# A change to a kernel

A Trainium2 kernel in raw Bass. Each change is traced through the code before it is run; then its result is given, and at the end why.

## The inputs

From the reference program:

~~~python
D_MODEL = 1024
BATCH = 1
SEQ = 512
DEPTH = 2
MIX_WIDTH = D_MODEL
A_WIDTH = MIX_WIDTH // 2
B_WIDTH = MIX_WIDTH - A_WIDTH
A_HEADS = 4
A_V_HEAD = A_WIDTH // A_HEADS
A_QK_HEAD = A_V_HEAD // 2
B_HEAD = 64
B_Q_HEADS = B_WIDTH // B_HEAD
B_KV_HEADS = 2
B_REP = B_Q_HEADS // B_KV_HEADS
GRID_W = 64
ROPE_THETA = 10000.0
NUM_BUCKETS = 32
MAX_DISTANCE = 128
Q_BLOCK = 128
EPS = 1e-6
SPLIT_SIZES = [A_WIDTH, A_WIDTH, A_WIDTH, A_WIDTH,
               B_WIDTH, B_KV_HEADS * B_HEAD, B_KV_HEADS * B_HEAD, B_WIDTH]
IN_COLS = sum(SPLIT_SIZES)
SPLIT_POINTS = [int(v) for v in np.cumsum(SPLIT_SIZES)[:-1]]
N_META = 16
BLOCK = 128
A_HEADS_2 = 8
A_HEAD_DIM = 64
IDX_HEADS = 8
IDX_DIM = 64
TOPK_MAX = 256
N_BUCKETS = 32
B_HEADS = 4
B_QK_DIM = 128
B_V_DIM = 256
ROPE_BASE = 10000.0
C_HEADS = 16
C_HEAD_DIM = 64
D_FF = 2816
CONV_WIDTH = 3
A_Q = A_HEADS_2 * A_HEAD_DIM
A_IQ = IDX_HEADS * IDX_DIM
B_QK = B_HEADS * B_QK_DIM
B_V = B_HEADS * B_V_DIM
EVEN_OUT = A_Q + B_V
def setup_inputs(seed=0):
    out = dict(first_inputs(seed))
    for name, value in second_inputs(seed + 1).items():
        if name != "x":
            out[name + "_2"] = value
    return out
def setup_inputs(seed=0):
    import zlib
    import numpy as np
    out = dict(_drawn_inputs(seed))
    spreads = {}
    factors = {'q_norm_g': 7.156,
     'k_norm_g': 6.982,
     'even_gn_gain_2': 3.692,
     'ffn_conv_b_2': 8.0,
     'rel_bias_2': 3.351}
    for name, (base, spread) in spreads.items():
        noise = np.random.default_rng([zlib.crc32(name.encode()), seed]).standard_normal(out[name].shape)
        drawn = base * np.exp(spread * noise) if base else spread * noise
        out[name] = __import__('jax').numpy.asarray(drawn.astype(out[name].dtype))
    for name, factor in factors.items():
        out[name] = (out[name] * factor).astype(out[name].dtype)
    return out
~~~

## The kernel

This version passes the check below. Parts that the changes do not touch are left out, as marked.

~~~python
import math
from contextlib import ExitStack
import numpy as np
import concourse.bass as bass
from concourse import mybir
F32 = mybir.dt.float32
F32R = mybir.dt.float32r
ACT = mybir.ActivationFunctionType
ALU = mybir.AluOpType
AX = mybir.AxisListType
P = 128
D = 1024
KD = D // P
SEQ = 512
NB1 = SEQ // P
META = 16
TOK = META + SEQ
NB2 = -(-TOK // P)
PAD = NB2 * P
# ... lines 20 to 22 left out
A_HEADS, A_DV, A_DQK = 4, 128, 64
B_HEADS, B_KV, B_D = 8, 2, 64
# ... lines 25 to 32 left out
R_HEADS, R_DK, R_DV = 4, 128, 256
WIDE2 = PAD
TABLE2 = PAD + P
S_HEADS = 16
D_FF = 2816
FF_CHUNKS = D_FF // P
FF_HALF = FF_CHUNKS // 2
# ... lines 40 to 47 left out
        self.sem, self.base = sem, COUNT_START
    def at(self, n):
        return self.base + n
def tables():
# ... lines 52 to 76 left out
    before = (n[:, None] < n[None, :]).astype(f)
# ... lines 78 to 85 left out
def open_core(nc, ctx, dram):
# ... lines 87 to 92 left out
    def sb(name, shape, dt=F32, side=None, into=ctx):
        return into.enter_context(nc.sbuf_tensor(own(name), shape, dt, side=side))
    def ps(name, shape, into=ctx):
        return into.enter_context(nc.psum_tensor(own(name), shape, F32))
# ... lines 97 to 100 left out
    c.sb, c.ps, c.count = sb, ps, count
    c.hT = sb("hT", [P, KD, TOK])
    c.square = sb("square", [P, 7, P])
    c.eye, c.may_see, c.rank_mask, c.logit_mask, c.before, c.from_key_on, c.flip = (
        c.square[:, i, :] for i in range(7))
    c.ones = sb("ones", [P, P])
# ... lines 107 to 110 left out
    c.hi = [sb(f"panel_hi{j}", [P, PANEL], F32R) for j in range(2)]
# ... lines 112 to 119 left out
    c.act_step = count("act_step")
# ... lines 121 to 123 left out
    c.squared = count("squared")
    c.normed = count("normed")
    c.norm_hi = count("norm_hi")
    c.norm_used = count("norm_used")
    c.staged_hi = count("staged_hi")
    c.staged_lo = count("staged_lo")
    c.scores_ready = count("scores_ready")
    c.logits_made = count("logits_made")
    c.exp_made = count("exp_made")
    c.weights_made = count("weights_made")
    c.turned = count("turned")
    c.turned_out = count("turned_out")
    c.mixed = count("mixed")
    c.mix_out = count("mix_out")
    c.ramped = count("ramped")
    c.masked = count("masked")
    c.dve_passed = count("dve_passed")
    c.pool_passed = count("pool_passed")
    c.later_made = count("later_made")
# ... lines 143 to 148 left out
def hold(eng, passed):
    eng.sem_inc(passed.sem, 1)
# ... lines 151 to 163 left out
    def __init__(self, chunks, cols, segments, dmas=1):
        self.chunks, self.cols, self.segments, self.dmas = chunks, cols, segments, dmas
# ... lines 166 to 168 left out
    for out, src in seg.load(panel_view(c.raw[slot], product), i):
        sp.dma_start(out, src).then_inc(c.landed[slot].sem, 16)
def product_stage(c, product, acts, split, ring, next_product, solo=False, pool_part=None):
# ... lines 172 to 182 left out
    with ExitStack() as stage:
# ... lines 184 to 198 left out
        def make_hi(act, n, p, slot, first=False):
# ... lines 200 to 215 left out
        with nc.Block() as block:
            @block.sync
            def _(sp):
                for n, s in enumerate(segs):
# ... lines 220 to 224 left out
                    begin = 1 if n == 0 else 0
# ... lines 226 to 291 left out
                def _(pool):
                    pool_part(pool)
# ... lines 294 to 325 left out
            def _(pool):
                pool.memset(c.ones[:], 1.0).then_inc(c.pool_step.sem, 1)
                pool.memset(c.eps[:], EPS).then_inc(c.pool_step.sem, 1)
# ... lines 329 to 373 left out
    parts = [(u, min(u + 512, table)) for u in range(0, table, 512)]
    steps = [(h, u, min(u + 448, width)) for h in range(heads) for u in range(0, width, 448)]
    with ExitStack() as stage:
        rows = c.sb("bias_rows", [BUCKETS, heads], into=stage)
# ... lines 378 to 383 left out
            def _(sp):
                sp.dma_start(rows[:], d[name]).then_inc(c.load_done.sem, 16)
                sp.dma_start(hot[:], d[hot_name]).then_inc(c.load_done.sem, 16)
                sp.wait_ge(c.act_step.sem, c.act_step.at(len(parts)))
                sp.dma_start(scratch, line[:]).then_inc(c.load_done.sem, 16)
                sp.wait_ge(c.load_done.sem, c.load_done.at(48))
                sp.dma_start(flipped[:], reversed_rows).then_inc(c.load_done.sem, 16)
            @block.tensor
            def _(pe):
                pe.wait_ge(c.load_done.sem, c.load_done.at(32))
                for n, (u, v) in enumerate(parts):
                    pe.matmul(psum[n % 2][0:heads, 0:v - u], rows[:], hot[:, u:v], start=True, stop=True).then_inc(c.pe_step.sem, 1)
                pe.wait_ge(c.load_done.sem, c.load_done.at(64))
                for n, (h, u, v) in enumerate(steps):
                    pe.wait_ge(c.act_step.sem, c.act_step.at(max(len(parts) + n - 1, len(parts))))
                    pe.matmul(psum[n % 2][:, 0:v - u], c.flip, flipped[:, h, u:v], start=True, stop=True).then_inc(c.pe_step.sem, 1)
            @block.scalar
            def _(act):
                for n, (u, v) in enumerate(parts):
                    act.wait_ge(c.pe_step.sem, c.pe_step.at(n + 1))
                    act.activation(line[:, u:v], psum[n % 2][0:heads, 0:v - u], ACT.Copy, scale=8.0).then_inc(c.act_step.sem, 1)
                for n, (h, u, v) in enumerate(steps):
                    act.wait_ge(c.pe_step.sem, c.pe_step.at(len(parts) + n + 1))
                    act.activation(sliding[:, h, u:v], psum[n % 2][:, 0:v - u], ACT.Copy).then_inc(c.act_step.sem, 1)
# ... lines 408 to 410 left out
def norm_stage(c, src, tokens, gain, parts=None, add_to=None, plain=None):
    nc = c.nc
    tiles = -(-tokens // P)
    with ExitStack() as stage:
        squares = [c.sb(f"squares{j}", [P, PAD], into=stage) for j in range(2)]
        normed = [c.sb(f"normed{j}", [P, TOK], into=stage) for j in range(2)]
# ... lines 417 to 419 left out
        sums = c.ps("sums", [P, 512], stage)
        spread = c.ps("spread", [P, 1024], stage)
        with nc.Block() as block:
# ... lines 423 to 437 left out
            def _(pe):
                for k in range(KD):
                    pe.wait_ge(c.squared.sem, c.squared.at(k + 1))
# ... lines 441 to 450 left out
            def _(dve):
                chain = Chain(dve, c.dve_step)
                dve.wait_ge(c.act_step.sem, c.act_step.at(1))
# ... lines 454 to 457 left out
                for k in range(KD):
                    out = plain[:, k, :] if plain is not None else normed[k % 2][:, 0:tokens]
                    if k >= 2 and plain is None:
                        dve.wait_ge(c.norm_used.sem, c.norm_used.at(k - 1))
                    dve.scalar_tensor_tensor(out=out, in0=src[:, k, :], scalar=c.gains[:, gain, k:k + 1],
                                             in1=spread[:, 0:tokens], op0=ALU.mult, op1=ALU.mult).then_inc(c.normed.sem, 1)
            @block.gpsimd
            def _(pool):
# ... lines 466 to 468 left out
                for k in range(KD):
                    if parts:
                        pool.wait_ge(c.norm_hi.sem, c.norm_hi.at(k + 1))
                        pool.tensor_tensor(parts[1][:, k, 0:tokens], normed[k % 2][:, 0:tokens],
                                           parts[0][:, k, 0:tokens].bitcast(F32), ALU.subtract).then_inc(c.norm_used.sem, 1)
                    elif add_to is not None:
                        pool.wait_ge(c.normed.sem, c.normed.at(k + 1))
                        pool.tensor_tensor(add_to[:, k, :], add_to[:, k, :], normed[k % 2][:, 0:tokens],
                                           ALU.add).then_inc(c.norm_used.sem, 1)
# ... lines 478 to 484 left out
        def _(pool):
            for t in tiles:
                pool.memset(t, 0.0).then_inc(c.pool_step.sem, 1)
            pool.wait_ge(c.pool_step.sem, c.pool_step.at(len(tiles)))
    c.pool_step.base += len(tiles)
def turn_stage(c, src, chunks, tiles, rows_of_last, plain=None, parts=None, scale=None):
    nc = c.nc
    tokens = (tiles - 1) * P + rows_of_last
    with ExitStack() as stage:
        psum = [c.ps(f"turn{j}", [P, 1024], stage) for j in range(3)]
        with nc.Block() as block:
            @block.tensor
            def _(pe):
                for k in range(chunks):
                    if k >= 3:
                        pe.wait_ge(c.turned_out.sem, c.turned_out.at(k - 2))
                    for t in range(tiles):
                        rows = rows_of_last if t == tiles - 1 else P
                        done = pe.transpose(psum[k % 3][:, t * P:t * P + rows], src(t, k)[0:rows, :], c.eye[0:rows, 0:rows])
                    done.then_inc(c.turned.sem, 1)
            @block.scalar
            def _(act):
                for k in range(chunks):
                    act.wait_ge(c.turned.sem, c.turned.at(k + 1))
                    if parts:
                        act.activation(parts[0][:, k, 0:tokens], psum[k % 3][:, 0:tokens], ACT.Copy).then_inc(c.act_step.sem, 1)
                    else:
                        act.activation(plain(k), psum[k % 3][:, 0:tokens], ACT.Copy, scale=scale(k)).then_inc(c.turned_out.sem, 1)
            if parts:
                @block.vector
                def _(dve):
                    for k in range(chunks):
                        dve.wait_ge(c.act_step.sem, c.act_step.at(k + 1))
                        dve.tensor_tensor(parts[1][:, k, 0:tokens], psum[k % 3][:, 0:tokens],
                                          parts[0][:, k, 0:tokens].bitcast(F32), ALU.subtract).then_inc(c.turned_out.sem, 1)
    c.turned.base += chunks
# ... lines 521 to 526 stand in the diff
    with ExitStack() as stage:
        rows = [c.sb(f"out_rows{j}", [P, D], into=stage) for j in range(2)]
        psum = [c.ps(f"turn{j}", [P, 512], stage) for j in range(4)]
        with nc.Block() as block:
            @block.tensor
            def _(pe):
                for n in range(2 * NB1):
                    b, half = divmod(n, 2)
                    if n >= 4:
                        pe.wait_ge(c.turned_out.sem, c.turned_out.at(n - 3))
                    for k in range(4):
                        done = pe.transpose(psum[n % 4][:, k * P:(k + 1) * P], fn[:, 4 * half + k, b * P:(b + 1) * P], c.eye)
                    done.then_inc(c.turned.sem, 1)
            @block.scalar
            def _(act):
                for n in range(2 * NB1):
                    b, half = divmod(n, 2)
                    if b >= 2:
                        act.wait_ge(c.stored[b % 2].sem, c.stored[b % 2].at(16 * (b // 2)))
                    act.wait_ge(c.turned.sem, c.turned.at(n + 1))
                    act.activation(rows[b % 2][:, half * 512:(half + 1) * 512], psum[n % 4][:], ACT.Copy).then_inc(c.turned_out.sem, 1)
            @block.sync
            def _(sp):
                for b in range(NB1):
                    sp.wait_ge(c.turned_out.sem, c.turned_out.at(2 * b + 2))
                    sp.dma_start(out[0, b * P:(b + 1) * P, :], rows[b % 2][:]).then_inc(c.stored[b % 2].sem, 16)
                for slot in range(2):
                    sp.wait_ge(c.stored[slot].sem, c.stored[slot].at(16 * (NB1 // 2)))
    c.turned.base += 2 * NB1
# ... lines 556 to 558 left out
def softmax_stage(c, kind, pairs, blocks, extent, q_of, k_of, v_of, y_of, d_v, bias=None, mask=None, neg_lam=None):
# ... lines 560 to 572 left out
    with ExitStack() as stage:
        q_hi, q_lo, k_hi, k_lo = head_slots(c, width)
# ... lines 575 to 587 left out
        scores = [c.ps(f"scores{j}", [P, 512 if one_bank else 1024], stage) for j in range(s_ring)]
        turned = [c.ps(f"turned{j}", [P, 512 if one_bank else 1024], stage) for j in range(t_ring)]
        mixed = [c.ps(f"mixed{j}", [P, 512], stage) for j in range(2)]
# ... lines 591 to 596 left out
        with nc.Block() as block:
            @block.scalar
            def _(act):
                def stage_high(i, j):
                    act.wait_ge(c.scores_ready.sem, c.scores_ready.at(M * i))
                    act.activation(q_hi[j][:, 0:wide], q_of(i, j), ACT.Copy).then_inc(c.staged_hi.sem, 1)
                    act.activation(k_hi[j][:, 0:wide], k_of(i, j), ACT.Copy).then_inc(c.staged_hi.sem, 1)
# ... lines 604 to 671 left out
            def _(pe):
                def score(i, n):
# ... lines 674 to 689 left out
                def turn(i, n):
                    x = extent(units[n][1])
                    if diff:
                        pe.wait_ge(c.weights_made.sem, c.weights_made.at(U * i + n + 1))
                        src = weights[n % 2]
                    else:
                        pe.wait_ge(c.exp_made.sem, c.exp_made.at(U * i + n + 1))
                        src = e[n % e_ring]
# ... lines 698 to 792 left out
    rows = weight.rearrange("(k p) n -> p k n", p=P)
# ... lines 794 to 809 left out
    into = Product(KD, 256, [Segment(4, columns(weight_in, 0, 256), T_tiles(), take_qk),
                             Segment(8, columns(weight_in, 1024, 256), N_tiles(NB1), take_rows),
                             Segment(1, columns(weight_in, 3072, 256), N_tiles(NB1), take_rows_tail)])
# ... lines 813 to 826 left out
            def _(sp):
                sp.dma_start(vectors[:], c.dram["diff_lambda"][layer:layer + 1]).then_inc(c.load_done.sem, 16)
# ... lines 829 to 841 left out
            def _(act):
                act.wait_ge(c.dve_step.sem, c.dve_step.at(2))
                act.activation(powers[:], dots[:], ACT.Exp).then_inc(c.act_step.sem, 1)
            @block.tensor
            def _(pe):
                pe.wait_ge(c.dve_step.sem, c.dve_step.at(4))
                pe.matmul(psum[:, 0:1], c.ones[0:1, :], value[:], start=True, stop=True).then_inc(c.pe_step.sem, 1)
# ... lines 849 to 855 left out
def rope_stage(c, layer, rows, turned):
# ... lines 857 to 859 left out
    with ExitStack() as stage:
# ... lines 861 to 863 left out
        sums = c.sb("rope_sums", [P, NB1, heads], into=stage)
        root = c.sb("rope_root", [P, NB1, heads], into=stage)
        rstd = c.sb("rope_rstd", [P, NB1, heads], into=stage)
        parts = [[c.sb(f"rope_part{n}{j}", [P, heads, B_D // 2], into=stage) for n in range(4)] for j in range(2)]
        with nc.Block() as block:
            @block.sync
            def _(sp):
                sp.dma_start(gains[:, 0:B_HEADS, :], repeated(c.dram["q_norm_g"][layer], B_HEADS)).then_inc(c.load_done.sem, 16)
                sp.dma_start(gains[:, B_HEADS:heads, :], repeated(c.dram["k_norm_g"][layer], B_KV)).then_inc(c.load_done.sem, 16)
                sp.dma_start(angles[:], c.dram["c_axial"].rearrange("(b p) (a n) -> p b a n", p=P, a=2)).then_inc(c.load_done.sem, 16)
# ... lines 874 to 888 left out
            def _(act):
                act.wait_ge(c.squared.sem, c.squared.at(NB1))
                act.activation(root[:], sums[:], ACT.Sqrt, scale=1.0 / B_D, bias=c.eps[:]).then_inc(c.act_step.sem, 1)
            @block.vector
            def _(dve):
# ... lines 894 to 901 left out
                for b in range(NB1):
                    x = rows[:, b, qk].rearrange("p (h n) -> p h n", h=heads)
                    by = rstd[:, b, :].unsqueeze(2).to_broadcast([P, heads, B_D])
# ... lines 905 to 919 left out
def gate_first_stage(c, layer, lam_init, rows, y):
    nc = c.nc
    with ExitStack() as stage:
        gain = c.sb("subln_gain", [P, A_HEADS, A_DV], into=stage)
        squares = [c.sb(f"subln_squares{j}", [P, A_HEADS * A_DV], into=stage) for j in range(2)]
        sums = c.sb("subln_sums", [P, NB1, A_HEADS], into=stage)
# ... lines 926 to 930 left out
            def _(sp):
                sp.dma_start(gain[:], repeated(c.dram["diff_subln_g"][layer], A_HEADS)).then_inc(c.load_done.sem, 16)
            @block.scalar
            def _(act):
                for b in range(NB1):
                    act.activation(rows[:, b, AG:AG + half], rows[:, b, AG:AG + half], ACT.Silu).then_inc(c.gate_silu.sem, 1)
                    act.activation(rows[:, b, BG:BG + half], rows[:, b, BG:BG + half], ACT.Silu).then_inc(c.gate_silu.sem, 1)
                act.wait_ge(c.squared.sem, c.squared.at(NB1))
                act.activation(root[:], sums[:], ACT.Sqrt, scale=1.0 / A_DV, bias=c.eps[:]).then_inc(c.act_step.sem, 1)
            @block.gpsimd
            def _(pool):
                for b in range(NB1):
                    if b >= 2:
                        pool.wait_ge(c.squared.sem, c.squared.at(b - 1))
                    pool.tensor_tensor(squares[b % 2][:], y[:, b, 0:half], y[:, b, 0:half], ALU.mult).then_inc(c.pool_step.sem, 1)
                for b in range(NB1):
                    pool.wait_ge(c.gate_silu.sem, c.gate_silu.at(2 * b + 2))
                    pool.tensor_tensor(y[:, b, half:D], y[:, b, half:D], rows[:, b, BG:BG + half], ALU.mult).then_inc(c.low_made.sem, 1)
# ... lines 949 to 968 left out
def first_layer(c, layer, cell, products, next_product, sliding):
    x = c.hT[:, :, META:TOK]
    into, out = products
    lam_init = 0.8 - 0.6 * math.exp(-0.3 * layer)
    everywhere = lambda b: SEQ
    with ExitStack() as layer_tiles:
        cell.rows = c.sb("rows", [P, NB1, IN1 - 1024], into=layer_tiles)
# ... lines 976 to 979 left out
            parts = [c.sb(f"normed_{n}", [P, KD, SEQ], F32R, into=stage) for n in ("hi", "lo")]
# ... lines 981 to 990 left out
        with ExitStack() as stage:
            roped = c.sb("roped", [P, NB1, 12 * B_D], into=stage)
            rope_stage(c, layer, cell.rows, roped)
            turn_stage(c, lambda t, k: roped[:, t, k * P:(k + 1) * P], 6, NB1, P, plain=lambda k: cell.qk[:, k, :],
                       scale=lambda k: 0.125 if k < 4 else 1.0)
# ... lines 996 to 1002 left out
            y_parts = [c.sb(f"y_{n}", [P, KD, SEQ], F32R, into=stage) for n in ("hi", "lo")]
# ... lines 1004 to 1007 left out
BLOCKS2 = range(NB2)
def seen(b):
    return min((b + 1) * P, TOK)
def row_of(tile, n):
    return tile[:, bass.ds(n, 1), :].rearrange("p a n -> p (a n)")
def index_stage(c, iq, ik, iw, score):
# ... lines 1014 to 1017 left out
    with ExitStack() as stage:
        q_hi, q_lo, k_hi, k_lo = head_slots(c, PAD)
        relu = [c.sb(f"index_relu{j}", [P, TOK], into=stage) for j in range(3)]
        scores = [c.ps(f"index_scores{j}", [P, 1024], stage) for j in range(4)]
        zero_tails(c, [t[:, TOK:PAD].bitcast(F32) for s in (q_hi, q_lo) for t in s])
        with nc.Block() as block:
            @block.scalar
            def _(act):
# ... lines 1026 to 1029 left out
                with act.Fori(0, pairs // 2) as i:
                    for j in range(2):
                        stage_high(i, j)
                    for n, (j, m, b) in enumerate(units):
                        act.wait_ge(c.scores_ready.sem, c.scores_ready.at(U * i + n + 1))
                        act.wait_ge(c.dve_step.sem, c.dve_step.at(U * i + max(n - 2, 0)))
                        act.activation(relu[n % 3][:, 0:seen(b)], scores[n % 4][:, 0:seen(b)], ACT.Relu,
                                       scale=0.125).then_inc(c.exp_made.sem, 1)
# ... lines 1038 to 1078 left out
def rank_stage(c, score, mask):
# ... lines 1080 to 1082 left out
    with ExitStack() as stage:
        best = c.sb("best", [P, NB2, 8], into=stage)
        with nc.Block() as block:
            @block.vector
            def _(dve):
# ... lines 1088 to 1095 left out
                before = c.dve_step.at(3 * n)
# ... lines 1097 to 1118 left out
        parts = [[c.sb(f"rotary_part{n}{j}", [P, heads, half], into=stage) for n in range(4)] for j in range(2)]
        with nc.Block() as block:
            @block.sync
            def _(sp):
                sp.dma_start(angles[:], c.dram["c_rotary"].rearrange("(b p) (a n) -> p b a n", p=P, a=2)).then_inc(c.load_done.sem, 16)
# ... lines 1124 to 1134 left out
            def _(dve):
                for b in BLOCKS2:
                    dve.wait_ge(c.masked.sem, c.masked.at(4 * b + 4))
                    x = rows[:, b, RQ:RV].rearrange("p (h e n) -> p h e n", h=heads, e=2)
                    a = parts[b % 2]
                    dve.tensor_tensor(x[:, :, 0, :], a[0][:], a[1][:], ALU.subtract)
                    dve.tensor_tensor(x[:, :, 1, :], a[2][:], a[3][:], ALU.add).then_inc(c.product_made.sem, 1)
# ... lines 1142 to 1144 left out
def retention_stage(c, turned, rows):
    nc = c.nc
    starts = [t * P for t in BLOCKS2]
    offset = [sum(PAD - s for s in starts[:t]) for t in range(NB2 + 1)]
    per_head = NB2
    M = 2 * NB2
    with ExitStack() as stage:
        q_hi, q_lo, k_hi, k_lo = head_slots(c, PAD)
        decay = c.sb("decay", [P, R_HEADS, TOK], into=stage)
        decayed = [c.sb(f"decayed{j}", [P, offset[NB2]], into=stage) for j in range(2)]
        scores = [c.ps(f"ret_scores{j}", [P, 1024], stage) for j in range(2)]
        mixed = [c.ps(f"ret_mixed{j}", [P, 512], stage) for j in range(2)]
        zero_tails(c, [t[:, TOK:PAD].bitcast(F32) for s in (q_hi, q_lo, k_hi, k_lo) for t in s])
        with nc.Block() as block:
            @block.sync
            def _(sp):
                sp.dma_start(decay[:], c.dram["c_decay"]).then_inc(c.load_done.sem, 16)
# ... lines 1162 to 1176 left out
            def _(pool):
                with pool.Fori(0, R_HEADS // 2) as i:
                    for j in range(2):
                        pool.wait_ge(c.staged_hi.sem, c.staged_hi.at(4 * i + 2 * j + 2))
                        pool.tensor_tensor(q_lo[j][:, 0:TOK], row_of(turned, 2 * i + j), q_hi[j][:, 0:TOK].bitcast(F32),
                                           ALU.subtract).then_inc(c.staged_lo.sem, 1)
                        pool.tensor_tensor(k_lo[j][:, 0:TOK], row_of(turned, 2 * i + j + R_HEADS), k_hi[j][:, 0:TOK].bitcast(F32),
                                           ALU.subtract).then_inc(c.staged_lo.sem, 1)
            @block.tensor
            def _(pe):
                def score(i, j):
# ... lines 1188 to 1245 left out
            def _(sp):
                sp.dma_start(gain[:], repeated(c.dram["even_gn_gain_2"][0], 1).rearrange("p a n -> p (a n)")).then_inc(c.load_done.sem, 16)
            @block.scalar
            def _(act):
                for b in BLOCKS2:
                    act.activation(rows[:, b, RG:RG + width], rows[:, b, RG:RG + width], ACT.Silu).then_inc(c.gate_silu.sem, 1)
                act.wait_ge(c.dve_step.sem, c.dve_step.at(2 * NB2 * R_HEADS))
                act.activation(root[:], moments[:, :, :, 1], ACT.Sqrt, bias=c.eps[:]).then_inc(c.act_step.sem, 1)
            @block.gpsimd
            def _(pool):
                pool.wait_ge(c.load_done.sem, c.load_done.at(16))
                for b in BLOCKS2:
                    pool.wait_ge(c.gate_silu.sem, c.gate_silu.at(b + 1))
                    pool.tensor_tensor(rows[:, b, RG:RG + width], rows[:, b, RG:RG + width], gain[:], ALU.mult).then_inc(c.masked.sem, 1)
# ... lines 1260 to 1289 left out
def take_rows_into(tile, cols=256):
# ... lines 1291 to 1315 left out
    parts = [c.sb(f"normed_{n}", [P, KD, PAD], F32R, side="right", into=stage) for n in ("hi", "lo")]
# ... lines 1317 to 1319 left out
def even_layer(c, cell, products, next_product):
    retention, selected, out = products
    split = token_split(False)
    with ExitStack() as layer:
        y = c.sb("y", [P, NB2, 1536], into=layer)
        with ExitStack() as half:
            with ExitStack() as stage:
                parts = normed_parts(c, stage, 4)
                cell.rows = c.sb("rows", [P, NB2, 3072], into=half)
                product_stage(c, retention, parts, split, 2, selected)
            turned = c.sb("turned", [P, 2 * R_HEADS, TOK], into=half)
# ... lines 1331 to 1335 left out
        with ExitStack() as half:
# ... lines 1337 to 1344 left out
            with ExitStack() as stage:
                score = c.sb("score", [P, NB2 - 1, TOK], into=stage)
                index_stage(c, cell.iq, cell.ik[:], cell.iw, score)
                rank_stage(c, score, mask)
            sliding = c.sb("sliding_bias", [P, A2_HEADS, WIDE2], into=half)
            bias_stage(c, "rel_bias_2", "c_hot2", A2_HEADS, TABLE2, WIDE2, sliding)
            softmax_stage(c, "heads", A2_HEADS // 2, NB2, seen,
                          lambda i, j: row_of(cell.qk, 2 * i + j), lambda i, j: row_of(cell.qk, 2 * i + j + 4),
                          lambda i, j, m, t: cell.v[:, t, bass.ds(64 * (4 * i + 2 * j + m), 64)],
                          lambda i, j, m, b: y[:, b, bass.ds(64 * (4 * i + 2 * j + m), 64)], 64,
                          bias=lambda i, j, m, u, v: sliding[:, bass.ds(4 * i + 2 * j + m, 1), u:v].rearrange("p a n -> p (a n)"),
                          mask=lambda b: mask[:, b - 1, :] if b else c.logit_mask)
        with ExitStack() as stage:
            parts = [c.sb(f"y_{n}", [P, 12, TOK], F32R, into=stage) for n in ("hi", "lo")]
            turn_stage(c, lambda t, k: y[:, t, k * P:(k + 1) * P], 12, NB2, TOK - 4 * P, parts=parts)
            product_stage(c, out, parts, split, 2, next_product, solo=True)
def odd_products(c, cell):
    w_in, w_out = c.dram["odd_w_in_2"][0], c.dram["odd_w_out_2"][0]
    into = Product(KD, 256, [Segment(8, columns(w_in, 0, 256), T_tiles(), take_into(lambda: cell.qk)),
                             Segment(4, columns(w_in, 2048, 256), N_tiles(NB2), take_rows_into(lambda: cell.v))])
    out = Product(KD, 256, [Segment(4, columns(w_out, 0, 256), T_tiles(), add_to_h(c, 2))])
    return into, out
def stick_stage(c, qk, v, y):
    nc = c.nc
    pairs = S_HEADS // 2
    BODY = 4
    cols = [TOK - t * P for t in BLOCKS2]
    offset = [sum(cols[:t]) for t in range(NB2 + 1)]
# ... lines 1373 to 1378 stand in the diff
        soft = c.sb("soft", [P, wide], into=stage)
        plus = c.sb("softplus", [P, wide], into=stage)
# ... lines 1381 to 1392 stand in the diff
        def over_steps(eng, step):
            def body(i, first, last):
                for n in range(BODY):
                    step(i, n, lambda lag: None if (first and n < lag) or (last and n >= lag) else n - lag)
            body(0, True, False)
            with eng.Fori(1, S_HEADS // BODY) as i:
                body(i, False, False)
            body(S_HEADS // BODY, False, True)
        def pair_of(i, a):
            return 2 * i + a // 2, (a // 2) % 2
# ... lines 1403 to 1409 stand in the diff
                    if a is not None and a % 2 == 0:
                        p, slot = pair_of(i, a)
                        act.wait_ge(c.scores_ready.sem, c.scores_ready.at(NB2 * (BODY * i + a - 2)))
                        act.activation(q_hi[slot][:, 0:TOK], row_of(qk, p), ACT.Copy).then_inc(c.staged_hi.sem, 1)
                        act.activation(k_hi[slot][:, 0:TOK], row_of(qk, p + pairs), ACT.Copy).then_inc(c.staged_hi.sem, 1)
                    a = work(MIX)
                    if a is not None:
                        act.wait_ge(c.normed.sem, c.normed.at(NB2 * (BODY * i + a + 1)))
                        act.wait_ge(c.mixed.sem, c.mixed.at(BODY * i + a - 1))
                        act.activation(weight[a % 2][:], z[a % 4][:], ACT.Exp).then_inc(c.exp_made.sem, 1)
                    a = work(SCORE)
                    if a is not None:
                        h = BODY * i + a
                        act.wait_ge(c.exp_made.sem, c.exp_made.at(h - 3))
                        for t in BLOCKS2:
# ... lines 1425 to 1431 stand in the diff
                        act.activation(x, x, ACT.Ln, bias=c.ones[:, 0:1]).then_inc(c.ramped.sem, 1)
                over_steps(act, step)
            @block.gpsimd
            def _(pool):
                def step(i, n, work):
                    a = work(0)
                    if a is not None and a % 2 == 0:
                        p, slot = pair_of(i, a)
                        pool.wait_ge(c.staged_hi.sem, c.staged_hi.at(BODY * i + a + 2))
                        pool.tensor_tensor(q_lo[slot][:, 0:TOK], row_of(qk, p), q_hi[slot][:, 0:TOK].bitcast(F32),
                                           ALU.subtract).then_inc(c.staged_lo.sem, 1)
                        pool.tensor_tensor(k_lo[slot][:, 0:TOK], row_of(qk, p + pairs), k_hi[slot][:, 0:TOK].bitcast(F32),
                                           ALU.subtract).then_inc(c.staged_lo.sem, 1)
                    a = work(SOFT)
# ... lines 1446 to 1457 stand in the diff
                dve.tensor_scalar(never[:], c.before, 1.0, -NEVER, ALU.subtract, ALU.mult).then_inc(c.turned_out.sem, 1)
                dve.wait_ge(c.turned_out.sem, c.turned_out.at(1))
                def step(i, n, work):
                    a = work(SOFT)
                    if a is not None:
                        h = BODY * i + a
                        dve.wait_ge(c.ramped.sem, c.ramped.at(h + 1))
                        dve.wait_ge(c.norm_used.sem, c.norm_used.at(h))
                        dve.tensor_tensor(plus[:], soft[:], z[a % 4][:], ALU.max).then_inc(c.dve_step.sem, 1)
                        dve.wait_ge(c.dve_step.sem, c.dve_step.at(h + 1))
                        for t in BLOCKS2:
                            x = tile(plus, t)[:, 0:edge[t]]
                            done = dve.tensor_tensor(x, x, c.before[:, 0:edge[t]], ALU.mult)
                        done.then_inc(c.squared.sem, 1)
                        for t in BLOCKS2:
# ... lines 1473 to 1558 stand in the diff
            with ExitStack() as stage:
                product_stage(c, into, normed_parts(c, stage, 5), split, 2, out)
# ... lines 1561 to 1567 stand in the diff
    down = c.dram["ffn_w_down_2"][layer].rearrange("(k p) n -> p k n", p=P)
    first = half * FF_HALF
    def load_from(skip):
        def load(out, i):
            at = bass.ds(P * i + P * (first + skip), P)
            return [(out[:, :, 0:P], gate[:, :, at]), (out[:, :, P:2 * P], up[:, :, at])]
        return load
    def take_from(skip):
        def take(who, eng, panel, slot, j, psum):
            p = panel + skip
            gated, conv, inner = cell.gate[slot], cell.conv[slot], cell.inner[slot]
            taps = [c.taps[:, layer, n, bass.ds(p + first, 1)] for n in range(4)]
            if who == "act":
                eng.activation(two(gated[:, 2:TOK + 2]), halves(psum, TOK), ACT.Copy).then_inc(c.gate_copied.sem, 1)
# ... lines 1582 to 1584 left out
                return eng.activation(row_of(cell.hi, p), inner[:], ACT.Copy)
# ... lines 1586 to 1596 left out
    def load_down(out, i):
        return [(out, down[:, first:first + FF_HALF, bass.ds(P * i, P)])]
    even = FF_HALF // 2 * 2
    into = Product(KD, 256, [Segment(even, load_from(0), T_tiles(), take_from(0)),
                             Segment(FF_HALF - even, load_from(even), T_tiles(), take_from(even))], dmas=2)
    out = Product(FF_HALF, P, [Segment(8, load_down, [("T", lambda w, k: w[:, k, :])], add_to_h(c, 1))])
    return into, out
def ffn_layer(c, layer, cells, products, next_product):
    split = token_split(False)
    with ExitStack() as stage:
        parts = normed_parts(c, stage, 6 + layer)
        hi, lo = (c.sb(f"inner_{n}", [P, FF_HALF, TOK], F32R, into=stage) for n in ("hi", "lo"))
# ... lines 1609 to 1612 left out
        def split_low(pool):
            def low(p, slot):
                pool.wait_ge(c.act_took.sem, c.act_took.at(p + 1))
                pool.tensor_tensor(row_of(lo, p), inner[slot][:], row_of(hi, p).bitcast(F32),
                                   ALU.subtract).then_inc(c.low_made.sem, 1)
# ... lines 1618 to 1670 left out
~~~

## The check

Each version is built for the chip and then run in the instruction-level simulator with its race detector on. The run must end, and the outputs must be finite and agree with the reference within bounds. A version can fail by a data race, a semaphore race, a deadlock, NaN or inf, wrong values, a read of memory that it has not written, or a refusal by the build. The simulator fills memory that was never written with NaN and refuses most reads of bytes that still belong to an earlier tile.

## Change 1, to the kernel above

~~~diff
--- before.py
+++ after.py
@@ -521,6 +521,18 @@
     c.turned_out.base += chunks
     if parts:
         c.act_step.base += chunks
+def split_stage(c, src, chunks, parts):
+    with c.nc.Block() as block:
+        @block.scalar
+        def _(act):
+            for k in range(chunks):
+                act.activation(parts[0][:, k, :], src[:, k, :], ACT.Copy).then_inc(c.act_step.sem, 1)
+        @block.vector
+        def _(dve):
+            for k in range(chunks):
+                dve.wait_ge(c.act_step.sem, c.act_step.at(k + 1))
+                dve.tensor_tensor(parts[1][:, k, :], src[:, k, :], parts[0][:, k, :].bitcast(F32), ALU.subtract)
+    c.act_step.base += chunks
 def output_stage(c, fn):
     nc = c.nc
     out = c.dram["out"]
@@ -1373,6 +1385,9 @@
     edge = [min(P, x) for x in cols]
     wide = offset[NB2]
     SCORE, SOFT, SUM, MIX = 1, 2, 3, 4
+    descending = list(reversed(BLOCKS2))
+    def places(t):
+        return [(0, META, SEQ), (SEQ, 0, META)] if t == 0 else [(t * P - META, 0, cols[t])]
     with ExitStack() as stage:
         q_hi, q_lo, k_hi, k_lo = head_slots(c, PAD)
         z = [c.sb(f"z{j}", [P, wide], into=stage) for j in range(4)]
@@ -1381,12 +1396,14 @@
         plus_hi = [c.sb(f"softplus_hi{j}", [P, wide], F32R, into=stage) for j in range(2)]
         plus_lo = [c.sb(f"softplus_lo{j}", [P, wide], F32R, into=stage) for j in range(2)]
         weight = [c.sb(f"stick{j}", [P, wide], into=stage) for j in range(2)]
-        all_keys = c.sb("all_keys", [P, P], F32R, into=stage)
         keys_on = c.sb("keys_on", [P, P], F32R, into=stage)
+        keys_before = c.sb("keys_before", [P, P], F32R, into=stage)
+        zeros = c.sb("zeros", [P, P], F32R, into=stage)
+        v_head = [c.sb(f"v_head{j}", [P, NB2, 64], into=stage) for j in range(2)]
         never = c.sb("stick_mask", [P, P], into=stage)
         scores = [c.ps(f"stick_scores{j}", [P, 1024], stage) for j in range(2)]
         sums = c.ps("stick_sums", [P, 1024], stage)
-        mixed = [c.ps(f"stick_mixed{j}", [P, 512], stage) for j in range(2)]
+        mixed = c.ps("stick_mixed", [P, 1024], stage)
         zero_tails(c, [t[:, TOK:PAD].bitcast(F32) for s in (k_hi, k_lo) for t in s])
         def tile(head_tile, t):
             return head_tile[:, offset[t]:offset[t + 1]]
@@ -1403,7 +1420,8 @@
         with nc.Block() as block:
             @block.scalar
             def _(act):
-                act.activation(all_keys[:], c.ones[:], ACT.Copy)
+                act.activation(keys_before[:], c.before, ACT.Copy)
+                act.activation(zeros[:], c.before, ACT.Copy, scale=0.0)
                 act.activation(keys_on[:], c.from_key_on, ACT.Copy).then_inc(c.gate_copied.sem, 1)
                 def step(i, n, work):
                     a = work(0)
@@ -1425,7 +1443,15 @@
                             act.wait_ge(c.scores_ready.sem, c.scores_ready.at(NB2 * h + t + 1))
                             act.activation(tile(z[a % 4], t), scores[(NB2 * n + t) % 2][:, 0:cols[t]], ACT.Copy,
                                            scale=0.125).then_inc(c.logits_made.sem, 1)
-                        act.wait_ge(c.masked.sem, c.masked.at(h + 1))
+                    a = work(SOFT)
+                    if a is not None:
+                        h = BODY * i + a
+                        act.wait_ge(c.squared.sem, c.squared.at(h + 1))
+                        act.wait_ge(c.turned.sem, c.turned.at(NB2 * (h - 1)))
+                        act.activation(plus_hi[a % 2][:], plus[:], ACT.Copy).then_inc(c.norm_hi.sem, 1)
+                    a = work(SCORE)
+                    if a is not None:
+                        act.wait_ge(c.masked.sem, c.masked.at(BODY * i + a + 1))
                         x = soft[:]
                         act.activation(x, x, ACT.Exp).then_inc(c.act_step.sem, 1)
                         act.wait_ge(c.act_step.sem, c.act_step.at(BODY * i + a + 1))
@@ -1446,12 +1472,14 @@
                     if a is not None:
                         h = BODY * i + a
                         hi, lo = plus_hi[a % 2], plus_lo[a % 2]
-                        pool.wait_ge(c.squared.sem, c.squared.at(h + 1))
-                        pool.wait_ge(c.turned.sem, c.turned.at(NB2 * (h - 1)))
-                        hold(pool, c.pool_passed)
-                        pool.tensor_copy(hi[:], plus[:]).then_inc(c.norm_hi.sem, 1)
                         pool.wait_ge(c.norm_hi.sem, c.norm_hi.at(h + 1))
                         pool.tensor_tensor(lo[:], plus[:], hi[:].bitcast(F32), ALU.subtract).then_inc(c.norm_used.sem, 1)
+                    a = work(SUM)
+                    if a is not None:
+                        h = BODY * i + a
+                        pool.wait_ge(c.mixed.sem, c.mixed.at(h - 1))
+                        hold(pool, c.pool_passed)
+                        pool.tensor_copy(v_head[a % 2][:], v[:, :, bass.ds(64 * h, 64)]).then_inc(c.weights_made.sem, 1)
                 over_steps(pool, step)
             @block.vector
             def _(dve):
@@ -1473,86 +1501,93 @@
                             x = tile(z[a % 4], t)[:, 0:edge[t]]
                             done = dve.tensor_tensor(x, x, never[:, 0:edge[t]], ALU.add)
                         done.then_inc(c.later_made.sem, 1)
+                    a = work(SUM)
+                    if a is not None:
+                        h = BODY * i + a
+                        dve.wait_ge(c.later_made.sem, c.later_made.at(h + 1))
+                        for order, t in enumerate(descending):
+                            dve.wait_ge(c.turned.sem, c.turned.at(NB2 * h + order + 1))
+                            for place, q, n_q in places(t):
+                                x = tile(z[a % 4], t)[:, q:q + n_q]
+                                done = dve.tensor_tensor(x, x, sums[:, place:place + n_q], ALU.subtract)
+                            done.then_inc(c.normed.sem, 1)
                     a = work(SCORE)
                     if a is not None:
                         h = BODY * i + a
                         dve.wait_ge(c.logits_made.sem, c.logits_made.at(NB2 * h + NB2))
                         dve.wait_ge(c.dve_step.sem, c.dve_step.at(h))
                         dve.tensor_scalar(soft[:], z[a % 4][:], 40.0, None, ALU.min).then_inc(c.masked.sem, 1)
-                    a = work(SUM)
-                    if a is not None:
-                        h = BODY * i + a
-                        dve.wait_ge(c.later_made.sem, c.later_made.at(h + 1))
-                        for t in BLOCKS2:
-                            dve.wait_ge(c.turned.sem, c.turned.at(NB2 * h + t + 1))
-                            x = tile(z[a % 4], t)
-                            dve.tensor_tensor(x, x, sums[:, 0:cols[t]], ALU.subtract).then_inc(c.normed.sem, 1)
                     a = work(MIX)
                     if a is not None:
-                        at = bass.ds(64 * (BODY * i + a), 64)
+                        rows = slice(64 * (a % 2), 64 * (a % 2) + 64)
                         dve.wait_ge(c.mixed.sem, c.mixed.at(BODY * i + a + 1))
-                        dve.tensor_copy(y[:, 0:NB2 - 1, at], mixed[a % 2][:, 0:(NB2 - 1) * 64].rearrange("p (b n) -> p b n", n=64)).then_inc(c.mix_out.sem, 1)
-                        dve.tensor_copy(y[0:META, NB2 - 1, at], mixed[a % 2][0:META, (NB2 - 1) * 64:NB2 * 64]).then_inc(c.mix_out.sem, 1)
+                        for place, q, n_q in places(0):
+                            done = dve.tensor_copy(row_of(y, 2 * i + a // 2)[rows, q:q + n_q], mixed[rows, place:place + n_q])
+                        done.then_inc(c.mix_out.sem, 1)
                 over_steps(dve, step)
             @block.tensor
             def _(pe):
                 pe.wait_ge(c.gate_copied.sem, c.gate_copied.at(1))
+                def score(i, n, a, t):
+                    h = BODY * i + a
+                    _, slot = pair_of(i, a)
+                    rows = slice(64 * (a % 2), 64 * (a % 2) + 64)
+                    out = scores[(NB2 * n + t) % 2]
+                    pe.wait_ge(c.logits_made.sem, c.logits_made.at(NB2 * h + t - 1))
+                    for u in range(0, cols[t], 512):
+                        w = min(u + 512, cols[t])
+                        for x, (q, k) in enumerate(((q_hi, k_hi), (q_lo, k_hi), (q_hi, k_lo))):
+                            done = pe.matmul(out[:, u:w], k[slot][rows, t * P:(t + 1) * P],
+                                             q[slot][rows, t * P + u:t * P + w], start=(x == 0), stop=(x == 2))
+                    done.then_inc(c.scores_ready.sem, 1)
+                def add_up(i, a, order, t):
+                    h = BODY * i + a
+                    pe.wait_ge(c.normed.sem, c.normed.at(NB2 * h + order))
+                    if order == 0:
+                        pe.matmul(sums[:, 0:SEQ], keys_on[:], zeros[:].unsqueeze(1).to_broadcast([P, SEQ // P, P]),
+                                  start=True, stop=False, skip_group_check=True)
+                    for keys, by in ((keys_before, t + 1), (keys_on, t)):
+                        for part in (plus_hi, plus_lo):
+                            for place, q, n_q in places(by) if by < NB2 else ():
+                                done = pe.matmul(sums[:, place:place + n_q], keys[:], tile(part[a % 2], by)[:, q:q + n_q],
+                                                 start=(place == SEQ and part is plus_hi),
+                                                 stop=(part is plus_lo), skip_group_check=True)
+                    done.then_inc(c.turned.sem, 1)
                 def step(i, n, work):
-                    a = work(SCORE)
-                    if a is not None:
-                        h = BODY * i + a
-                        _, slot = pair_of(i, a)
-                        rows = slice(64 * (a % 2), 64 * (a % 2) + 64)
-                        pe.wait_ge(c.staged_lo.sem, c.staged_lo.at(BODY * i + 2 * (a // 2) + 2))
-                        for t in BLOCKS2:
-                            out = scores[(NB2 * n + t) % 2]
-                            pe.wait_ge(c.logits_made.sem, c.logits_made.at(NB2 * h + t - 1))
-                            for u in range(0, cols[t], 512):
-                                w = min(u + 512, cols[t])
-                                for x, (q, k) in enumerate(((q_hi, k_hi), (q_lo, k_hi), (q_hi, k_lo))):
-                                    done = pe.matmul(out[:, u:w], k[slot][rows, t * P:(t + 1) * P],
-                                                     q[slot][rows, t * P + u:t * P + w], start=(x == 0), stop=(x == 2))
-                            done.then_inc(c.scores_ready.sem, 1)
-                    a = work(SUM)
-                    if a is not None:
-                        h = BODY * i + a
-                        pe.wait_ge(c.norm_used.sem, c.norm_used.at(h + 1))
-                        for t in BLOCKS2:
-                            pe.wait_ge(c.normed.sem, c.normed.at(NB2 * h + t))
-                            for part in (plus_hi, plus_lo):
-                                for later in range(t, NB2):
-                                    keys = keys_on if later == t else all_keys
-                                    begin = (later - t) * P
-                                    for u, w in ((begin, min(512, cols[t])), (512, cols[t])):
-                                        if w > u:
-                                            done = pe.matmul(sums[:, u:w], keys[:], tile(part[a % 2], later)[:, u - begin:w - begin],
-                                                             start=(later == t and part is plus_hi),
-                                                             stop=(later == NB2 - 1 and part is plus_lo), skip_group_check=True)
-                            done.then_inc(c.turned.sem, 1)
+                    new, old = work(SCORE), work(SUM)
+                    if new is not None:
+                        pe.wait_ge(c.staged_lo.sem, c.staged_lo.at(BODY * i + 2 * (new // 2) + 2))
+                    if old is not None:
+                        pe.wait_ge(c.norm_used.sem, c.norm_used.at(BODY * i + old + 1))
+                    for order, t in enumerate(descending):
+                        if new is not None:
+                            score(i, n, new, order)
+                        if old is not None:
+                            add_up(i, old, order, t)
                     a = work(MIX)
                     if a is not None:
                         h = BODY * i + a
+                        rows = slice(64 * (a % 2), 64 * (a % 2) + 64)
                         pe.wait_ge(c.exp_made.sem, c.exp_made.at(h + 1))
-                        pe.wait_ge(c.mix_out.sem, c.mix_out.at(2 * (h - 1)))
-                        for b in BLOCKS2:
-                            rows = min(P, TOK - b * P)
-                            for t in range(b + 1):
-                                at = offset[t] + (b - t) * P
-                                done = pe.matmul(mixed[a % 2][0:rows, b * 64:(b + 1) * 64], weight[a % 2][:, at:at + rows],
-                                                 v[:, t, bass.ds(64 * h, 64)], start=(t == 0), stop=(t == b))
+                        pe.wait_ge(c.weights_made.sem, c.weights_made.at(h + 1))
+                        pe.wait_ge(c.mix_out.sem, c.mix_out.at(h))
+                        for t in BLOCKS2:
+                            for place, q, n_q in places(t):
+                                done = pe.matmul(mixed[rows, place:place + n_q], v_head[a % 2][:, t, :], tile(weight[a % 2], t)[:, q:q + n_q],
+                                                 start=(t == 0), stop=(t == NB2 - 1 or place == SEQ), skip_group_check=True)
                         done.then_inc(c.mixed.sem, 1)
                 over_steps(pe, step)
     for counter, n in ((c.staged_hi, S_HEADS), (c.staged_lo, S_HEADS), (c.scores_ready, NB2 * S_HEADS), (c.logits_made, NB2 * S_HEADS),
                        (c.masked, S_HEADS), (c.act_step, S_HEADS), (c.ramped, S_HEADS), (c.dve_step, S_HEADS), (c.squared, S_HEADS),
                        (c.norm_hi, S_HEADS), (c.norm_used, S_HEADS), (c.later_made, S_HEADS), (c.turned, NB2 * S_HEADS),
-                       (c.normed, NB2 * S_HEADS), (c.exp_made, S_HEADS), (c.mixed, S_HEADS), (c.mix_out, 2 * S_HEADS),
+                       (c.normed, NB2 * S_HEADS), (c.exp_made, S_HEADS), (c.mixed, S_HEADS), (c.mix_out, S_HEADS), (c.weights_made, S_HEADS),
                        (c.gate_copied, 1), (c.turned_out, 1)):
         counter.base += n
 def odd_layer(c, cell, products, next_product):
     into, out = products
     split = token_split(False)
     with ExitStack() as layer:
-        y = c.sb("y", [P, NB2, D], into=layer)
+        y = c.sb("y", [P, KD, TOK], into=layer)
         with ExitStack() as half:
             cell.qk = c.sb("qk", [P, 16, TOK], into=half)
             cell.v = c.sb("v", [P, NB2, D], into=half)
@@ -1561,7 +1596,7 @@
             stick_stage(c, cell.qk, cell.v, y)
         with ExitStack() as stage:
             parts = [c.sb(f"y_{n}", [P, KD, TOK], F32R, into=stage) for n in ("hi", "lo")]
-            turn_stage(c, lambda t, k: y[:, t, k * P:(k + 1) * P], KD, NB2, TOK - 4 * P, parts=parts)
+            split_stage(c, y, KD, parts)
             product_stage(c, out, parts, split, 2, next_product, solo=True)
 def ffn_products(c, layer, half, cell):
     up, gate = (c.dram[n][layer].rearrange("(k p) n -> p k n", p=P) for n in ("ffn_w_up_2", "ffn_w_gate_2"))
~~~

### Trace

1. Hunks in order.
- New `split_stage`: ACT writes `parts[0]`, DVE writes `parts[1]`; `act_step`.
- `descending` and `places(t)`.
- Tiles: `all_keys` goes; `keys_before`, `zeros`, `v_head[2]` come; `mixed` becomes one [P,1024] PSUM tile.
- ACT start: three constant copies, `gate_copied`.
- ACT step: the `plus_hi` copy moves here from Pool; `norm_hi`.
- Pool: `lo` only, plus the `v_head` copy; `weights_made`.
- DVE: SUM now runs before SCORE, descending; MIX writes a transposed `y`; `mix_out` counts 1 per head.
- PE: SCORE and SUM interleave; SUM keeps a running sum; MIX swaps operands.
- Counter bases; `y` is [P,KD,TOK]; `turn_stage` is replaced by `split_stage`.

2. Geometry. TOK = 528, NB2 = 5, cols = 528, 400, 272, 144, 16, offsets 0, 528, 928, 1200, 1344, 1360. `places`: t=0 gives (0,16,512),(512,0,16); t=1 (112,0,400); t=2 (240,0,272); t=3 (368,0,144); t=4 (496,0,16). Query token s ≥ 16 is always at s-16; tokens 0..15 are at 512..527. Bank 0 ends exactly at 512, so no matmul crosses a bank. All pieces in bank 0 end at or before 512, e.g. 112+400.

3. Space. PSUM: scores 2×2 banks, sums 2, mixed 2: 8; before 4+2+2 = 8. SBUF: the stage gains 512 (net of constants) + 2×5×64×4 = 2560, so 3072 bytes per partition; `y` falls from 20480 to 16896, minus 3584. The net is 512 less.

4. Running sum. Order 0, t=4: `pe.matmul(sums[:, 0:SEQ], keys_on[:], zeros...` with `start=True` clears bank 0 and writes zeros to all 512 columns. Then by=5 is skipped and by=4 adds `keys_on` at 496. Order 1, t=3: `keys_before` on tile 4, `keys_on` on tile 3. Does on + before make all keys? `before` is `n[:, None] < n[None, :]`; `from_key_on` sits in omitted lines, but its name and its use in the old diagonal (own softplus subtracted with z) match n[:,None] ≥ n[None,:], the complement. Order 4, t=0: `keys_before` on tile 1, `keys_on` on tile 0, both places. The bank 1 start is `place == SEQ and part is plus_hi`; it occurs once, by=0 under `keys_on`; the lo part then adds. The Trainium skill (PSUM) says a start clears only the bank containing the output, so bank 0 is spared. Every later bank 0 write has start False and finds the bits set. Sums are right.

5. Can PE write `sums` while DVE reads it? PE waits `normed.at(NB2 * h + order)` before each order; DVE waits `turned.at(NB2 * h + order + 1)`. For h=0, order 1: PE needs 1 normed, DVE gives it after t=4. For t=0, DVE has two subtractions and one increment on the second, on a FIFO engine. Head h order 0 waits for 5h, all of the previous head. Strict alternation closes the bank conflict, the zeroing matmul included, since it follows the wait. A read of a partial sum in mid-group when synchronised is allowed by that page.

6. The zeroing operand. `zeros` is F32R, written by `scale=0.0` from a finite mask; `keys_on` carries `gate_copied`, after `keys_before` and `zeros` on the same FIFO. The rhs is [P,4,128] with step 0 against an output of [P,512]: 512 columns each side. Whether the builder compares the shapes dimension by dimension is not shown; this stays a residual risk.

7. `plus` hand-offs, head h. ACT waits `squared.at(h + 1)` and `turned.at(NB2 * (h - 1))`, so `plus_hi[h%2]` is free of head h-2. Pool waits only `norm_hi.at(h + 1)`: does it still cover `plus_lo`'s old readers? ACT passed the `turned` wait before that increment, so yes, transitively. DVE overwrites `plus` after `norm_used.at(h)`, which follows Pool's read and, through `norm_hi`, ACT's read.

8. Deadlock, middle step n. ACT: stage, exp of n-4, logits n-1, plus_hi n-2, soft exp/ln n-1. DVE: soft n-2, sum n-3, min n-1, copy n-4. PE: score n-1 with sum n-3, mix n-4. Pool: stage, lo n-2, v_head n-3.
- DVE soft n-2 needs `ramped` from ACT step n-1 and `norm_used` from Pool step n-1: free.
- PE sum n-3 needs `norm_used` from Pool step n-1 and alternates with DVE sum; scores need ACT logits copies, which precede ACT's `squared` wait.
- ACT plus_hi needs DVE soft of this step and `turned` through head n-4, from PE step n-1.
- ACT then waits `masked` from DVE min, after DVE sum, which needs all five PE orders; those need at most logits already issued by ACT. No cycle.
- PE mix n-4 needs ACT exp of this step, whose `normed` comes from DVE step n-1, and Pool's step n-1 `v_head`. Free.
The last body (i=4) has SCORE at n=0, SOFT at n<2, SUM at n<3, MIX at all n; PE's new is None for n≥1 and `old` still runs. The first body skips MIX entirely.

9. `v_head`. Pool for head h waits `mixed.at(h - 1)`, heads through h-2, which last read slot h%2. PE waits `weights_made.at(h + 1)`. Pool reads SBUF only. Rows past 528 in v tile 4 were contracted before too, and their weights are masked to zero by `never`.

10. MIX. The output is rows 64*(a%2), M=64, N up to 512 fp32, start partition 0 or 64, a legal column tile position. t=0 starts both banks; t=1..4 accumulate into bank 0; the stop at t=4 or place 512. `start` on rows 64..127 clears only those quadrants. `mix_out.at(h)` makes PE wait until DVE has copied all earlier heads, so no bank sharing between PE and DVE. DVE copies PSUM rows to the same SBUF rows.

11. Layout of `y`. Head h=4i+a goes to chunk 2i+a//2 = h//2, rows 64·(h%2): feature 64h+d is at partition (64h+d) mod 128 of chunk h//2, as the old transpose gave. For a=-4, a//2=-2 and a%2=0 hold. Tokens 16..527 and 0..15 are both written: all 528.

12. Scores. `score(i, n, new, order)` passes t ascending 0..4; the bank (5n+t)%2 matches ACT's. The `logits_made` wait is unchanged. z slot reuse is still held by `exp_made.at(h - 3)`.

13. `split_stage`. The ACT increment k+1 precedes DVE's read of chunk k; shapes are [P,8,528]; the base rises 8. DVE's writes carry no increment. Do later PE reads follow them? The old `turn_stage` incremented but nothing waited on its last `turned_out` in the block, so the ordering there already came from the block end; the code of that end is not printed. The Trainium skill describes drain as waiting until an engine is fully idle, which would cover unincremented writes; a small uncertainty remains.

14. Bases. `mix_out` 16, `weights_made` 16, `norm_hi` 16 with ACT as the only incrementer, `turned` and `normed` 80. All match their loops.

15. Weighing. No ordering gap or arithmetic fault appears. The riskiest new access is PE's running accumulation in `sums` beside DVE's reads; `pe.wait_ge(c.normed.sem, c.normed.at(NB2 * h + order))` closes it. Remaining doubt lies with the builder's view of the broadcast zero operand and the block end after `split_stage`. The forecast is that the version passes.

Verdict before the run: it passes the check (chance of passing: 80 in 100).

### Result

The version passed the check.

## Why change 1 passed

A near version deadlocked:

~~~text
DeadlockException: Deadlock detected!
simulate(): machine quiescent with 44 timeline(s) still parked — deadlock:
  core 0 I-17514: parked on SemWait { wait: SyncWait { sync_type: semaphore, id: 121, ant_name: Some("scores_ready"), wait_mode: sem_ge_imm, wait_value: Some(241), wait_reg: None }, receive_overhead_ns: 8 }
  core 0 I-17823: parked on SemWait { wait: SyncWait { sync_type: semaphore, id: 117, ant_name: Some("norm_hi"), wait_mode: sem_ge_imm, wait_value: Some(59), wait_reg: None }, receive_overhead_ns: 35 }
[cut]
~~~

From that version to this one:

~~~diff
--- before.py
+++ after.py
@@ -1502,10 +1502,4 @@
                             done = dve.tensor_tensor(x, x, never[:, 0:edge[t]], ALU.add)
                         done.then_inc(c.later_made.sem, 1)
-                    a = work(SCORE)
-                    if a is not None:
-                        h = BODY * i + a
-                        dve.wait_ge(c.logits_made.sem, c.logits_made.at(NB2 * h + NB2))
-                        dve.wait_ge(c.dve_step.sem, c.dve_step.at(h))
-                        dve.tensor_scalar(soft[:], z[a % 4][:], 40.0, None, ALU.min).then_inc(c.masked.sem, 1)
                     a = work(SUM)
                     if a is not None:
@@ -1518,4 +1512,10 @@
                                 done = dve.tensor_tensor(x, x, sums[:, place:place + n_q], ALU.subtract)
                             done.then_inc(c.normed.sem, 1)
+                    a = work(SCORE)
+                    if a is not None:
+                        h = BODY * i + a
+                        dve.wait_ge(c.logits_made.sem, c.logits_made.at(NB2 * h + NB2))
+                        dve.wait_ge(c.dve_step.sem, c.dve_step.at(h))
+                        dve.tensor_scalar(soft[:], z[a % 4][:], 40.0, None, ALU.min).then_inc(c.masked.sem, 1)
                     a = work(MIX)
                     if a is not None:
~~~

The place most easily broken is the new interleaving on the tensor engine: each `score(i, n, new, order)` alternates with `add_up(i, old, order, t)`. From order 1 on, `add_up` waits `c.normed.at(NB2 * h + order)`, which the vector engine's SUM block gives. The line that keeps this alive is the position of SUM before SCORE in the vector step.

In the near version SCORE came first. At the first step with both, new head 2 and old head 0, the vector engine waits `logits_made.at(15)` before any subtraction. PE issues scores 0 and 1 and the sum of order 0, then waits `normed.at(1)`. Scores 2 to 4 are never issued, so `logits_made` cannot reach 15.

The message fits this: a `scores_ready` wait is ACT's, at this step the one in its logits loop since staging is done only for even heads, and a `norm_hi` wait is Pool's before `lo`, because ACT's `plus_hi` copy follows the loop. By this account the first is a link of the cycle, ACT waiting for a score that PE has not issued, and the second is a victim. The other two links, PE on `normed` and the vector engine on `logits_made`, are not in the printed part, and the counter bases are left out, so 241 and 59 cannot be tied to heads exactly.

With SUM first, the subtractions need, besides `later_made` from the vector engine's own step before, only `turned`, and PE's scores, once past the `staged_lo` and `norm_used` waits, need, besides the `normed` that these subtractions give, only logits copied by ACT, whose copies come before its `squared` and `masked` waits. The rule comes from the code: waits on an engine block everything behind them in its program.

On a chip. No chip run of this version is shown, and a pass in the simulator leaves that open.

The trace in hindsight. Step 8 decided it: it put the vector minimum after the sum and found that the five PE orders need of ACT's step only logits copies that ACT issues before its `squared` wait. Step 15 ranked the `sums` accumulation as riskiest, whereas the near run shows the order of SUM and SCORE to be at least as fragile. 

Step 4 took the content of `from_key_on` from its name and its use in the old diagonal, and step 9 leaned on the old contraction for the padded rows of `v`; both rest on left-out lines. The pass settles, for build and simulator only, the broadcast zero operand of step 6 and the block end of step 13.

To carry over. When two loops are interleaved on one engine, check that the engine answering both does not wait for the last trip of one before serving the first trip of the other, where the interleaved loops wait for that service before they go on.
